# A change to a kernel

A Trainium2 kernel in raw Bass. Each change is traced through the code before it is run; then its result is given, and at the end why.

## The inputs

From the reference program:

~~~python
D_MODEL = 1024
BATCH = 1
SEQ = 512
DEPTH = 1
MIX_WIDTH = D_MODEL
N_BRANCH = 3
CONV_A_K = 3
CONF_K = 31
CHUNK = 128
SGU_HEADS = 8
SGU_HEAD_DIM = MIX_WIDTH // SGU_HEADS
D_FF = 4 * D_MODEL
EPS = 1e-6
IN_COLS = 3 * MIX_WIDTH + 2 * MIX_WIDTH + 2 * MIX_WIDTH + N_BRANCH * D_MODEL
SPLITS = tuple(int(s) for s in np.cumsum([MIX_WIDTH] * 7 + [D_MODEL] * 2))
kernel_name = "hybrid_conv_sgu_gated_block"
_drawn_inputs = setup_inputs
def setup_inputs(seed: int = 0) -> dict:
    key = jax.random.key(seed)
    ks = jax.random.split(key, 24)
    n = jax.random.normal
    f32 = jnp.float32
    def gain(k, shape):
        return 1.0 + 0.05 * n(k, shape, f32)
    return {
        "x": n(ks[0], (BATCH, SEQ, D_MODEL), f32),
        "norm_mix_pre": gain(ks[1], (DEPTH, D_MODEL)),
        "norm_mix_post": gain(ks[2], (DEPTH, D_MODEL)),
        "norm_ffn_pre": gain(ks[3], (DEPTH, D_MODEL)),
        "norm_ffn_post": gain(ks[4], (DEPTH, D_MODEL)),
        "w_in": n(ks[5], (DEPTH, D_MODEL, IN_COLS), f32) * D_MODEL ** -0.5,
        "conv_a_w": n(ks[6], (DEPTH, CONV_A_K, MIX_WIDTH), f32) * CONV_A_K ** -0.5,
        "conf_dw_w": n(ks[7], (DEPTH, CONF_K, MIX_WIDTH), f32) * CONF_K ** -0.5,
        "conf_dw_b": 0.02 * n(ks[8], (DEPTH, MIX_WIDTH), f32),
        "conf_ln_g": gain(ks[9], (DEPTH, MIX_WIDTH)),
        "conf_ln_b": 0.02 * n(ks[10], (DEPTH, MIX_WIDTH), f32),
        "sgu_ln_g": gain(ks[11], (DEPTH, MIX_WIDTH)),
        "sgu_ln_b": 0.02 * n(ks[12], (DEPTH, MIX_WIDTH), f32),
        "sgu_ws": n(ks[13], (DEPTH, SGU_HEADS, CHUNK, CHUNK), f32) * CHUNK ** -0.5,
        "sgu_b": 1.0 + 0.1 * n(ks[14], (DEPTH, SGU_HEADS, CHUNK), f32),
        "w_branch": n(ks[15], (DEPTH, N_BRANCH, MIX_WIDTH, D_MODEL), f32) * MIX_WIDTH ** -0.5,
        "w_out": n(ks[16], (DEPTH, D_MODEL, D_MODEL), f32) * D_MODEL ** -0.5,
        "w_ff1": n(ks[17], (DEPTH, D_MODEL, D_FF), f32) * D_MODEL ** -0.5,
        "w_ff2": n(ks[18], (DEPTH, D_FF, D_MODEL), f32) * D_FF ** -0.5,
    }
def setup_inputs(seed=0):
    import zlib
    import numpy as np
    out = dict(_drawn_inputs(seed))
    spreads = {}
    factors = {'conf_dw_b': 4.471,
     'conf_ln_g': 2.931,
     'conf_ln_b': 8.0,
     'sgu_ln_g': 4.687,
     'sgu_ln_b': 8.0}
    for name, (base, spread) in spreads.items():
        noise = np.random.default_rng([zlib.crc32(name.encode()), seed]).standard_normal(out[name].shape)
        drawn = base * np.exp(spread * noise) if base else spread * noise
        out[name] = __import__('jax').numpy.asarray(drawn.astype(out[name].dtype))
    for name, factor in factors.items():
        out[name] = (out[name] * factor).astype(out[name].dtype)
    return out
~~~

## The kernel

This version passes the check below. Parts that the changes do not touch are left out, as marked.

~~~python
from contextlib import ExitStack
import concourse.bass as bass
from concourse import mybir
F32 = mybir.dt.float32
F32R = mybir.dt.float32r
ALU = mybir.AluOpType
ACT = mybir.ActivationFunctionType
P = 128
D = 1024
SEQ = 512
KT = D // P
CH = SEQ // P
HALF = D // 2
CONV_A = 3
CONF_K = 31
PAD = CONF_K - 1
QUARTERS = 4
EPS = 1e-6
ROOT_D = 32
# ... lines 20 to 29 stand in the diff
COL_LN_G = COL_CONF_B + 1
COL_LN_B = COL_LN_G + 1
COL_SGU_G = COL_LN_B + 1
COL_SGU_B = COL_SGU_G + 1
COLS = COL_SGU_B + 1
ROW_MIX_PRE, ROW_MIX_POST, ROW_FFN_PRE, ROW_FFN_POST = range(4)
U_V = 0
U_MIX = U_V + 2 * CH
# ... lines 38 to 48 left out
SET_OF = {1: "11", 2: "12", 4: "22", 5: "22-21", 3: "21+12-11-22", 6: "21-22-11", 7: "11-21"}
# ... lines 50 to 70 left out
    _, f, product, h = piece_of(u)
# ... lines 72 to 74 left out
def ff_loads(u):
    many = sum(is_loaded(v) for v in earlier_in_slot(u))
# ... lines 77 to 83 left out
def source(u, added=False):
    q, f, product, h = piece_of(u)
# ... lines 86 to 88 left out
    at = 2 * (2 * k_half + n_half) if f == UP else CH * n_half + 2 * k_half
# ... lines 90 to 100 left out
    earlier = sum(2 * is_read(p, n) for p in range(q) for n in ORDER[DOWN])
# ... lines 102 to 108 left out
SQUARES = ((2, 0), (3, 0), (2, 1), (3, 1), (0, 1), (1, 1), (0, 0), (1, 0))
# ... lines 110 to 114 left out
BLOCKS = ((0, 0), (1, 0), (2, 0), (0, 1), (1, 1), (2, 1), (3, 0), (3, 1))
# ... lines 116 to 118 left out
class Count:
    def __init__(self, first, i=None, per=0):
        self.first, self.i, self.per = first, i, per
    def plus(self, n):
        return Count(self.first + n, self.i, self.per)
    def times(self, n, more=0):
        here = n * self.first + more
        return here if self.i is None else self.i * (n * self.per) + here
    @property
    def ring(self):
        return self.first % RING
    @property
    def raw(self):
        return self.first % RAW
# ... lines 133 to 139 stand in the diff
        def sb(name, shape, dt=F32):
            place[name] = -(-nc.sbuf_base // 32) * 32
            return ctx.enter_context(nc.sbuf_tensor(name, shape, dt))
        def over(name, shape, first, skip=0, dt=F32):
            return nc.alloc_sbuf_tensor_at(name, shape, dt, offset=place[first] + 4 * skip)
        def sem(name):
            return ctx.enter_context(nc.semaphore(name))
        raw = sb("raw", [P, RAW, D])
        w_hi = sb("w_hi", [P, RING, D], F32R)
        w_lo = sb("w_lo", [P, RING, D], F32R)
        b_hi = sb("b_hi", [P, KT, SEQ], F32R)
        b_lo = sb("b_lo", [P, KT, SEQ], F32R)
        a_hi = sb("a_hi", [P, KT, SEQ], F32R)
        a_lo = sb("a_lo", [P, KT, SEQ], F32R)
        c_hi = sb("c_hi", [P, KT, SEQ], F32R)
        c_lo = sb("c_lo", [P, KT, SEQ], F32R)
        wide = sb("wide", [P, CH * D])
        by_token = wide[:, :].rearrange("p (c n) -> p c n", c=CH)
# ... lines 158 to 160 left out
        row = [glu_flat[:, n * D:(n + 1) * D] for n in range(3)]
        weighted = glu_flat[:, 3 * D:4 * D]
        nrm = glu_flat[:, 0:KT * SEQ].rearrange("p (k t) -> p k t", k=KT)
        conf_flat = sb("conf", [P, KT * SEQ])
        conf = conf_flat[:, :].rearrange("p (k t) -> p k t", k=KT)
        resid = conf_flat[:, :].rearrange("p (c n) -> p c n", c=CH)
# ... lines 167 to 174 left out
        u_act = sb("u_act", [P, SEQ])
        y_s = sb("y_s", [P, SEQ])
        cols = sb("cols", [P, KT, COLS])
        ident = sb("ident", [P, P])
        mean_of = sb("mean_of", [P, P])
        ones = sb("ones", [P, P], F32R)
        bias = sb("bias", [P, P])
        bn = sb("bn", [P, CH, 2, 6])
        mv = sb("mv", [P, CH, 2])
        v_rstd = sb("v_rstd", [P, 2, CH])
        sumsq = sb("sumsq", [P, 6 * CH])
        meansq = sb("meansq", [P, 4 * CH])
# ... lines 187 to 192 stand in the diff
                 row[0], row[1], raw_d[:, 0, :], raw_d[:, 1, :]]
        def set_over(name, first, skip=0, many=4):
            return over(name, [P, many, CH, HALF_T], first, skip * D, dt=F32R)
        x_plain_hi, x_plain_lo = set_over("x_plain_hi", "b_hi"), set_over("x_plain_lo", "b_lo")
        x_diff_hi, x_diff_lo = set_over("x_diff_hi", "a_hi", 0, 3), set_over("x_diff_lo", "a_lo", 0, 3)
        h_hi, h_lo = set_over("h_hi", "c_hi"), set_over("h_lo", "c_lo")
        h22_hi, h22_lo = set_over("h22_hi", "a_hi", 3, 1), set_over("h22_lo", "a_lo", 3, 1)
# ... lines 200 to 207 left out
        def plain(name, first, skip=0):
            return over(name, [P, CH, HALF_T], first, skip * D)
        x_of = {"11": plain("x11", "b_hi", 3), "12": plain("x12", "b_lo", 3), "21": plain("x21", "y_a"),
                "22-21": plain("x22_21", "conf"), "21-22-11": plain("x_s2", "c_hi", 0),
                "21+12-11-22": plain("x_s4", "c_hi", 1), "11-21": plain("x_s3", "c_hi", 2)}
        h_of = {"22": plain("h22", "duo"), "21": plain("h21", "y_a"), "11": plain("h11", "conf", 0),
                "12": plain("h12", "conf", 1)}
        back = over("back", [P, CH, D], "b_hi")
        end = over("end", [P, 4, D], "b_lo")
        end_row = end[:, 0, :]
        last_weighted = {2: end[:, 1, :], 3: end[:, 2, :], 0: end[:, 3, :], 1: over("end_a", [P, D], "a_hi")}
        raw_loaded = [sem(f"raw_loaded{n}") for n in range(SLOTS)]
        summed = sem("summed")
# ... lines 221 to 227 stand in the diff
        w_hi_ready = sem("w_hi_ready")
        w_lo_ready = sem("w_lo_ready")
        unit_done = sem("unit_done")
        consts_ready = sem("consts_ready")
# ... lines 232 to 234 left out
        rstd_ready = sem("rstd_ready")
        normed = sem("normed")
        turned = sem("turned")
        act_hi_ready = sem("act_hi_ready")
        act_lo_ready = sem("act_lo_ready")
        v_ready = sem("v_ready")
# ... lines 241 to 302 left out
        def block_whole(engine, c, half, before, first_unit):
            if c < CH - 1:
                engine.wait_ge(block_done, before + BLOCKS.index((c, half)) + 1)
            else:
                engine.wait_ge(unit_done, first_unit + CH * (half + 1))
        block = ctx.enter_context(nc.Block())
        @block.sync
        def _(sp):
            def load(unit, slot):
                sp.dma_start(raw[:, slot, :], units_d[unit]).then_inc(raw_loaded[slot], 16)
# ... lines 313 to 327 stand in the diff
                    sp.wait_ge(w_lo_ready, i * RAW + (slot - RAW + 1))
                    load(i * RAW + slot, slot)
            def ff_load(q, f, product):
                for h in range(2):
                    u = ff_unit(q, f, product, h)
                    slot = ff_slot(u)
                    if earlier_in_slot(u) and slot < RAW:
                        sp.wait_ge(summed, sums_beside(q, f, h) - 2)
                    elif earlier_in_slot(u):
                        sp.wait_ge(w_lo_ready, earlier_in_slot(u)[-1] + 1)
                    elif slot < 2:
                        sp.wait_ge(w_lo_ready, u - RAW + 1)
                    elif slot < 4:
                        sp.wait_ge(spatial_done, KT)
                        sp.wait_ge(a_step, 3 * KT)
                        sp.wait_ge(s_step, 3 * KT)
                    elif slot < 6:
                        sp.wait_ge(y_c_lo, KT)
                    elif slot < 8:
                        sp.wait_ge(mixed_in, 4 * CH)
                    else:
                        sp.wait_ge(mixed_kept[CH - 2 + h], 16)
                        sp.wait_ge(sumsq_ready, 4 * CH)
                    sp.dma_start(slots[slot], units_d[source(u)]).then_inc(raw_loaded[slot], 16)
            def side_load(q, f):
                for h in range(2):
                    sp.wait_ge(w_lo_ready, ff_unit(q, f, 1, h) + 1)
# ... lines 355 to 359 left out
            for c in range(CH):
                if c == CH - 1:
                    ff_load(0, UP, 3)
                sp.wait_ge(mixed_in, 4 * c + 4)
                sp.dma_start(kept_d[c * P:(c + 1) * P, :], resid[:, c, :]).then_inc(mixed_kept[c], 16)
            side_load(0, UP)
            def behind_sums(q, f, product):
                u = ff_unit(q, f, product, 1)
                sp.wait_ge(raw_added[ff_slot(u)], sums_in_slot(u))
# ... lines 369 to 387 left out
            sp.wait_ge(unit_done, ff_unit(QUARTERS - 1, UP, 4, 1) + 1)
            for c in range(CH):
                sp.wait_ge(mixed_kept[c], 16)
            sp.dma_start(end_row, rows_d[ROW_FFN_POST:ROW_FFN_POST + 1, :].to_broadcast([P, D])
                         ).then_inc(end_row_loaded, 16)
            sp.dma_start(back[:, :, :], kept_d.rearrange("(c p) n -> p c n", p=P)).then_inc(back_loaded, 16)
            for n, c in enumerate(FINAL):
                for half in range(2):
                    sp.wait_ge(out_ready, 2 * n + half + 1)
                    w = slice(half * HALF, (half + 1) * HALF)
                    sp.dma_start(out_d[c * P:(c + 1) * P, w], by_token[:, c, w]).then_inc(out_stored, 16)
            sp.wait_ge(out_stored, 16 * 2 * CH)
        @block.gpsimd
        def _(pool):
            nc.gpsimd.memset(power[:, :], -0.5).then_inc(consts_ready, 1)
            nc.gpsimd.memset(ident[:, :], 0.0).then_inc(consts_ready, 1)
            nc.gpsimd.memset(mean_of[:, :], 1.0 / D).then_inc(consts_ready, 1)
            nc.gpsimd.memset(ones[:, :].bitcast(F32), 1.0).then_inc(consts_ready, 1)
            pool.wait_ge(consts_ready, 4)
            nc.gpsimd.affine_select(out=ident[:, :], in_=ident[:, :], compare_op=ALU.not_equal,
                                    fill=1.0, base=0, pattern=[[-1, P]],
                                    channel_multiplier=1).then_inc(consts_ready, 1)
            steps = 0
            def inverse_rms(n, column, second=None):
# ... lines 412 to 414 left out
                nc.gpsimd.tensor_scalar(meansq[:, n:n + 1], sumsq[:, column:column + 1], other, EPS,
                                        ALU.add, ALU.add).then_inc(meansq_step, 1)
# ... lines 417 to 434 left out
            nc.gpsimd.tensor_scalar(v_rstd[:, 0, :], mv[:, :, 1], 1.0, EPS, ALU.mult,
                                    ALU.add).then_inc(v_rstd_ready, 1)
# ... lines 437 to 444 left out
            for j in range(KT):
                pool.wait_ge(conf_tap, KT * (N_OWN + N_NEXT) + N_LATE * (j + 1))
                if j == 0:
                    pool.wait_ge(s_step, 3 * KT)
                    nc.gpsimd.tensor_copy(u_act[:, :], conf[:, j, :]).then_inc(chan_sum, 1)
                else:
                    pool.wait_ge(chan_sum, j)
                    nc.gpsimd.tensor_tensor(u_act[:, :], u_act[:, :], conf[:, j, :],
                                            ALU.add).then_inc(chan_sum, 1)
            for j in range(1, KT):
# ... lines 455 to 457 left out
                nc.gpsimd.tensor_tensor(nrm[:, 0, :], nrm[:, 0, :], nrm[:, j, :],
                                        ALU.add).then_inc(sq_sum, 1)
            def add_block(q, f, product, halves=(0, 1)):
                for h in halves:
                    u = ff_unit(q, f, product, h)
                    slot = ff_slot(u)
                    if is_loaded(u):
                        pool.wait_ge(raw_loaded[slot], ff_loads(u))
                    else:
                        pool.wait_ge(w_lo_ready, earlier_in_slot(u)[-1] + 1)
                    pool.dma_start(slots[slot], units_d[source(u, added=True)],
                                   accum_op=ALU.add).then_inc(raw_added[slot], 16)
# ... lines 470 to 490 left out
            for n, c in enumerate(FINAL):
                first = min(SQUARES.index((c, half)) for half in range(2))
                pool.wait_ge(sumsq_ready, 4 * CH + first + 1)
                nc.gpsimd.tensor_scalar(meansq[:, 3 * CH + n:3 * CH + n + 1],
                                        sumsq[:, 4 * CH + first:4 * CH + first + 1], EPS, 0.0,
                                        ALU.add, ALU.add).then_inc(meansq_step, 1)
        @block.scalar
        def _(act):
            def copy_hi(dst, src, scale=1.0):
                return nc.scalar.activation(dst, src, ACT.Copy, scale=scale)
            def split_hi(u, into=None, free=True):
                act.wait_ge(raw_loaded[u.raw], u.loads())
                if free and u.first >= RING:
                    act.wait_ge(unit_done, u.times(1, 1 - RING))
                copy_hi(w_hi[:, u.ring, :] if into is None else into,
                        raw[:, u.raw, :]).then_inc(w_hi_ready, 1)
            def ff_hi(u, into=None, free=True):
                slot = ff_slot(u)
                q, f, product, h = piece_of(u)
                if by_dma(u):
                    act.wait_ge(raw_added[slot], sums_in_slot(u))
                elif product == 7:
                    act.wait_ge(summed, sums_beside(q, f, h))
                else:
                    act.wait_ge(raw_loaded[slot], ff_loads(u))
                if free:
                    act.wait_ge(unit_done, u + 1 - RING)
                copy_hi(w_hi[:, u % RING, :] if into is None else into, slots[slot]).then_inc(w_hi_ready, 1)
            def after(u):
                act.wait_ge(unit_done, u.times(1, 1))
# ... lines 521 to 555 stand in the diff
                if j.first:
                    act.wait_ge(glu_ready, j.times(1))
                nc.scalar.activation(th, ps[:, 0, :], ACT.Tanh, scale=0.5).then_inc(th_ready, 1)
                split_hi(u.plus(RING))
                after(u.plus(1))
                split_hi(u.plus(1 + RING))
                act.wait_ge(cols_scaled, 1)
                act.wait_ge(glu_ready, j.times(1, 1))
                nc.scalar.activation(conf[:, tile, :], glu[:, tile, 0:SEQ], ACT.Identity,
                                     bias=cols[:, tile, COL_CONF_B:COL_CONF_B + 1],
                                     scale=cols[:, tile, COL_CONF:COL_CONF + 1]
# ... lines 567 to 570 left out
                nc.scalar.activation(v_tile[:, :, :], by_token[:, :, bass.ds(j.times(P), P)],
                                     ACT.Copy).then_inc(v_tile_ready, 1)
# ... lines 573 to 575 left out
                nc.scalar.activation(h_copy, ps[:, 2, :], ACT.Copy).then_inc(h_copied, 1)
# ... lines 577 to 582 left out
                nc.scalar.activation(y_a[:, :], prod[:, 0:SEQ], ACT.Copy,
                                     scale=cols[:, tile, COL_A:COL_A + 1]).then_inc(a_tap0, 1)
# ... lines 585 to 587 left out
                copy_hi(b_hi[:, tile, :], y_a[:, :]).then_inc(y_a_hi, 1)
# ... lines 589 to 591 left out
                nc.scalar.activation(u_act[:, :], ps[:, 5, :],
                                     ACT.Gelu_apprx_tanh).then_inc(u_ready, 1)
                split_hi(u.plus(5 + RING))
                act.wait_ge(s_step, j.times(3, 3))
                copy_hi(c_hi[:, tile, :], y_s[:, :]).then_inc(y_s_hi, 1)
# ... lines 597 to 601 left out
            def gate(u, n, b):
# ... lines 603 to 605 left out
                nc.scalar.activation(duo[:, b, :], ps[:, 2 * b, :], ACT.Tanh,
                                     scale=0.5).then_inc(gate_ready, 1)
# ... lines 608 to 619 left out
            for j in range(KT):
                u = Count(U_GATE + 2 * KT + 2 * j)
                gate(u, Count(KT + j), j % 2)
                if j in (2, 3):
                    for t in range(4 * (j - 2), 4 * (j - 1)):
                        act.wait_ge(centred, t + 1)
                        nc.scalar.activation(nrm[:, t, :], conf[:, t, :], ACT.Square).then_inc(squared, 1)
                if j == 5:
                    act.wait_ge(var_step, 2)
                    nc.scalar.activation(y_s[:, :], y_s[:, :], ACT.Sqrt).then_inc(conf_rstd, 1)
                behind_branch(u)
                for t in SILU_TILES.get(j, ()):
                    act.wait_ge(scaled, t + 1)
                    nc.scalar.activation(nrm[:, t, :], conf[:, t, :], ACT.Identity,
                                         bias=cols[:, t, COL_LN_B:COL_LN_B + 1],
                                         scale=cols[:, t, COL_LN_G:COL_LN_G + 1]).then_inc(affine, 1)
                    act.wait_ge(affine, t + 1)
                    nc.scalar.activation(conf[:, t, :], nrm[:, t, :], ACT.Tanh,
                                         scale=0.5).then_inc(silu_th, 1)
                for t in SILU_TILES.get(j, ()):
                    act.wait_ge(silu, t + 1)
                    copy_hi(b_hi[:, t, :], nrm[:, t, :], 0.5).then_inc(y_c_hi, 1)
            act.wait_ge(y_c_lo, KT)
            act.dma_start(resid[:, :, :], x_d.rearrange("(c p) n -> p c n", p=P)).then_inc(x_again, 16)
            for n, r in enumerate((ROW_MIX_POST, ROW_FFN_PRE)):
                act.dma_start(row[n], rows_d[r:r + 1, :].to_broadcast([P, D])).then_inc(rows_again, 16)
            with act.Fori(0, KT // 2) as i:
                for b in range(2):
# ... lines 648 to 652 left out
                    copy_hi(c_hi[:, j.times(1), :], merged[:, j.times(1), :], 0.5).then_inc(merged_hi, 1)
                    split_hi(u.plus(1 + RING))
            for n in range(CH):
                split_hi(Count(U_OUT + CH + n), resident(a_hi, n), free=False)
            def first_ff(units):
                for n in units:
                    act.wait_ge(unit_done, U_OUT + n + 1)
                    ff_hi(U_FF + n, free=False)
            def part(c):
# ... lines 662 to 668 stand in the diff
                        dst = x_of[name][:, :, part(c)]
                        nc.scalar.activation(dst, src, ACT.Copy).then_inc(x_copied, 1)
                        act.wait_ge(x_copied, 2 * c + g + 1)
                        copy_hi(xs_hi[name][:, :, part(c)], dst).then_inc(x_hi_ready, 1)
                    elif g == 0:
                        nc.scalar.activation(x_of["21"][:, :, part(c)], src, ACT.Copy).then_inc(x_copied, 1)
                    else:
                        copy_hi(xs_hi["22"][:, :, part(c)], src).then_inc(x_hi_ready, 1)
                if c >= 2:
# ... lines 678 to 682 left out
                    copy_hi(xs_hi["22-21"][:, :, part(c)], x_of["22-21"][:, :, part(c)]).then_inc(x_hi_ready, 1)
            def x_difference_hi(name, done):
                act.wait_ge(x_diff, done)
                copy_hi(xs_hi[name], x_of[name][:, :, :]).then_inc(x_hi_ready, 1)
# ... lines 687 to 708 left out
            def keep(q, product, name, h=None):
                bank = up_bank(q, product)
                if h is None:
                    dst, src = h_of[name][:, :, :], ps[:, bank:bank + 2, :]
                    src = src.rearrange("p b (e t) -> p (b e) t", e=2)
                else:
                    dst = h_of[name][:, 2 * h:2 * h + 2, :]
                    src = ps[:, bank + h, :].rearrange("p (e t) -> p e t", e=2)
                nc.scalar.activation(dst, src, ACT.Copy).then_inc(kept, 1)
            def rectify(q, n, name, sign):
                h = h_of[name][:, :, :]
                nc.scalar.activation(h, h, ACT.Relu, scale=sign).then_inc(rectified, 1)
                act.wait_ge(rectified, 4 * q + n)
                nc.scalar.activation(h, h, ACT.Square).then_inc(hidden, 1)
            def set_hi(q, name):
                copy_hi(hs_hi[name], h_of[SOURCE[name]][:, :, :]).then_inc(set_hi_ready, 1)
            for q in range(QUARTERS):
# ... lines 726 to 791 left out
                for product in ORDER[DOWN]:
# ... lines 793 to 802 left out
                    for n, (c, half) in enumerate(SQUARES):
# ... lines 804 to 810 left out
                        if (c, 1 - half) in SQUARES[:n]:
# ... lines 812 to 814 left out
                            nc.scalar.activation(rstd[:, last:last + 1], sumsq[:, 4 * CH + n:4 * CH + n + 1],
                                                 ACT.Sqrt, bias=meansq[:, last:last + 1]).then_inc(end_root, 1)
        @block.vector
        def _(dve):
            def lo(dst, src, hi, scale=None):
                if scale is None:
                    return nc.vector.tensor_tensor(dst, src, hi, ALU.subtract)
                return nc.vector.scalar_tensor_tensor(out=dst, in0=src, scalar=scale, in1=hi,
                                                      op0=ALU.mult, op1=ALU.subtract)
            def split_lo(u, into=None, hi=None):
                dve.wait_ge(w_hi_ready, u.times(1, 1))
                lo(w_lo[:, u.ring, :] if into is None else into, raw[:, u.raw, :],
                   w_hi[:, u.ring, :] if hi is None else hi).then_inc(w_lo_ready, 1)
            def ff_lo(u, into=None, hi=None):
                dve.wait_ge(w_hi_ready, u + 1)
                lo(w_lo[:, u % RING, :] if into is None else into, slots[ff_slot(u)],
# ... lines 831 to 854 stand in the diff
            def statistics(half):
                for c in range(CH):
                    dve.wait_ge(v_ready, half * CH + c + 1)
                    nc.vector.bn_stats(bn[:, c, half, :],
                                       by_token[:, c, half * HALF:(half + 1) * HALF]).then_inc(bn_ready, 1)
            for n in range(2 * CH):
# ... lines 861 to 866 stand in the diff
            dve.wait_ge(bn_ready, 2 * CH)
            for c in range(CH):
                nc.vector.bn_aggr(mv[:, c, :], bn[:, c, :, :]).then_inc(bn_ready, 1)
            dve.wait_ge(v_rstd_ready, 2)
            for c in range(CH):
                nc.vector.tensor_scalar(by_token[:, c, :], by_token[:, c, :], mv[:, c, 0:1],
                                        v_rstd[:, 1, c:c + 1], ALU.subtract, ALU.mult).then_inc(v_normed, 1)
# ... lines 874 to 876 left out
            def conf_taps(tile, first, many, before):
                for n in range(many):
# ... lines 879 to 881 left out
                    nc.vector.scalar_tensor_tensor(
                        out=conf[:, tile, :], in0=glu[:, tile, k:k + SEQ],
                        scalar=cols[:, tile, COL_CONF + k:COL_CONF + k + 1], in1=conf[:, tile, :],
                        op0=ALU.mult, op1=ALU.add).then_inc(conf_tap, 1)
            def mix_tile(u, j, b, first):
# ... lines 887 to 908 left out
                nc.vector.scalar_tensor_tensor(out=glu[:, tile, PAD:], in0=th, scalar=1.0,
                                               in1=ps[:, 1, :], op0=ALU.add,
                                               op1=ALU.mult).then_inc(glu_ready, 1)
# ... lines 912 to 919 left out
                nc.vector.tensor_tensor(prod[:, CONV_A - 1:], ps[:, 3, :], h_copy,
                                        ALU.mult).then_inc(prod_ready, 1)
# ... lines 922 to 924 left out
                for k in range(1, CONV_A):
                    if k > 1:
                        dve.wait_ge(a_step, j.times(3, k - 1))
                    nc.vector.scalar_tensor_tensor(
                        out=y_a[:, :], in0=prod[:, k:k + SEQ],
                        scalar=cols[:, tile, COL_A + k:COL_A + k + 1], in1=y_a[:, :],
                        op0=ALU.mult, op1=ALU.add).then_inc(a_step, 1)
                after(u.plus(4))
                dve.wait_ge(a_step, j.times(3, 2))
                nc.vector.tensor_tensor(y_a[:, :], ps[:, 4, :], y_a[:, :], ALU.mult).then_inc(a_step, 1)
# ... lines 935 to 937 left out
                lo(b_lo[:, tile, :], y_a[:, :], b_hi[:, tile, :]).then_inc(y_a_lo, 1)
# ... lines 939 to 941 left out
                nc.vector.scalar_tensor_tensor(out=bias[:, :], in0=ps[:, 7, 0:P],
                                               scalar=cols[:, tile, COL_SGU_B:COL_SGU_B + 1],
                                               in1=bs_row[:, b, :], op0=ALU.mult,
                                               op1=ALU.add).then_inc(s_step, 1)
                dve.wait_ge(s_step, j.times(3, 1))
                by_chunk = "p (c t) -> p c t"
                nc.vector.scalar_tensor_tensor(out=y_s[:, :].rearrange(by_chunk, c=CH),
# ... lines 949 to 951 left out
                                               op0=ALU.mult, op1=ALU.add).then_inc(s_step, 1)
                dve.wait_ge(u_ready, j.times(1, 1))
                dve.wait_ge(s_step, j.times(3, 2))
                nc.vector.tensor_tensor(y_s[:, :], y_s[:, :], u_act[:, :], ALU.mult).then_inc(s_step, 1)
                taps_own(3)
                dve.wait_ge(y_s_hi, j.times(1, 1))
                lo(c_lo[:, tile, :], y_s[:, :], c_hi[:, tile, :]).then_inc(y_s_lo, 1)
            for b in range(2):
                mix_tile(Count(U_MIX + PER_TILE * b), Count(b), b, first=b == 0)
            with dve.Fori(0, KT // 2 - 1) as i:
                for b in range(2):
                    mix_tile(Count(U_MIX + PER_TILE * (2 + b), i, 2 * PER_TILE), Count(2 + b, i, 2), b,
                             first=False)
# ... lines 965 to 1092 left out
            def sum_beside(q, f, h):
                slot = slots[slot_of(f, 7) + h]
# ... lines 1095 to 1097 left out
            def join(q, product, name, h=None):
                bank = up_bank(q, product)
                if h is None:
                    at, src = h_of[name][:, :, :], ps[:, bank:bank + 2, :].rearrange("p b (e t) -> p (b e) t", e=2)
                else:
                    at = h_of[name][:, 2 * h:2 * h + 2, :]
# ... lines 1104 to 1127 left out
            def finish(n, halves=(0, 1)):
                c = FINAL[n]
                scale = rstd[:, 3 * CH + n:3 * CH + n + 1]
# ... lines 1131 to 1134 left out
                for half in halves:
                    nc.vector.scalar_tensor_tensor(out=by_token[:, c, half_of(half)],
# ... lines 1137 to 1139 left out
                                                   op1=ALU.add).then_inc(out_ready, 1)
            for q in range(QUARTERS):
# ... lines 1142 to 1221 left out
                dve.wait_ge(set_lo_ready, len(H_ORDER) * q + 3)
                minus(h_of["11"], h_of["22"], h_of["11"]).then_inc(hidden_diff, 1)
                set_lo(q, "12")
                dve.wait_ge(hidden_diff, 4 * q + 3)
# ... lines 1226 to 1232 stand in the diff
                        add_product(q, product, 0)
                    if product == 3 and q < QUARTERS - 1:
                        sum_beside(q, DOWN, 1)
                    last_set = {1: "21+12-11-22", 2: "21-22-11", 3: "11-21"}.get(product)
# ... lines 1237 to 1277 left out
        def _(pe):
# ... lines 1279 to 1296 left out
            def token_block(c, piece, hi, low, right_hi, right_lo, bank):
                for n in range(2):
                    k = 2 * piece + n
                    t, w = slice(c * P, (c + 1) * P), slice(n * HALF, (n + 1) * HALF)
                    mm = products(bank, hi[:, k, t], low[:, k, t], right_hi[:, w], right_lo[:, w],
                                  k == 0, k == KT - 1)
                return mm
            def token_unit(u, piece, half, hi, low):
                ready(u)
                for c in range(CH):
                    mm = token_block(c, piece, hi, low, w_hi[:, u.ring, :], w_lo[:, u.ring, :],
                                     half * CH + c)
                mm.then_inc(unit_done, 1)
            def turn(n, c, banks):
                pe.wait_ge(normed, n + 1)
                for g in range(2):
                    for k in range(4):
                        at = (4 * g + k) * P
                        mm = nc.tensor.transpose(ps[:, banks + g, k * P:(k + 1) * P],
                                                 by_token[:, c, at:at + P], ident[:, :])
                    mm.then_inc(turned, 1)
            def resident_products(first_unit, hi, low, second_hi, second_lo, before_piece, between):
                for n, piece in BLOCK_PIECES:
                    c, half = BLOCKS[n]
                    u = Count(first_unit + half * CH + piece)
                    if c == 0:
                        ready(u)
                        if half == 0:
                            before_piece(piece)
                    w = ((w_hi[:, u.ring, :], w_lo[:, u.ring, :]) if half == 0 else
                         (resident(second_hi, piece), resident(second_lo, piece)))
                    mm = token_block(c, piece, hi, low, *w, 2 * c + half)
                    if c == CH - 1:
                        mm.then_inc(unit_done, 1)
# ... lines 1331 to 1339 stand in the diff
                                     start=True, stop=True)
# ... lines 1341 to 1358 stand in the diff
                    for n in range(PER_TILE):
                        channel_unit(Count(U_MIX + PER_TILE * b + n, i, 2 * PER_TILE), a_hi, a_lo, n)
                    pe.wait_ge(v_tile_ready, j.times(1, 1))
                    pe.wait_ge(ws_masked, j.times(1, 1))
                    nc.tensor.matmul(ps[:, 7, 0:P], ones[:, :].bitcast(F32), ws_raw[:, b, :], start=True, stop=True)
                    for c in range(CH):
                        mm = nc.tensor.matmul(ps[:, 6, c * P:(c + 1) * P], v_tile[:, c, :],
                                              ws_raw[:, b, :], start=True, stop=True)
                    mm.then_inc(spatial_done, 1)
            def pair(u, hi, low, b, whole=None):
# ... lines 1369 to 1375 left out
            for j in range(KT):
# ... lines 1377 to 1381 left out
                if j == 4:
                    pe.wait_ge(sq_sum, KT - 1)
                    nc.tensor.matmul(ps[:, 5, :], mean_of[:, :], nrm[:, 0, :], start=True,
                                     stop=True).then_inc(stat_done, 1)
            first_gate = Count(U_GATE + 4 * KT)
            channel_unit(first_gate, a_hi, a_lo, 0)
            channel_unit(first_gate.plus(1), b_hi, b_lo, 1, lambda k: pe.wait_ge(y_c_lo, k + 1))
            pair(first_gate.plus(2), b_hi, b_lo, 1)
            with pe.Fori(0, KT // 2 - 1) as i:
                for b in range(2):
                    pair(Count(U_GATE + 4 * KT + 4 + 2 * b, i, 4), b_hi, b_lo, b)
# ... lines 1393 to 1399 stand in the diff
                return product in ON_TOP_OF
            def up_unit(q, product, h, between=None):
                u = ff_unit(q, UP, product, h)
                hi, low = xs_hi[SET_OF[product]], xs_lo[SET_OF[product]]
                ready(Count(u))
                for e in range(2):
                    out = ps[:, up_bank(q, product) + h, e * HALF_T:(e + 1) * HALF_T]
                    free = on(product) or e == 1
                    for k in range(CH):
                        w = slice((CH * e + k) * P, (CH * e + k + 1) * P)
                        nc.tensor.matmul(out, w_hi[:, u % RING, w], hi[:, k, :], start=not free and k == 0,
                                         stop=False, skip_group_check=free)
                        nc.tensor.matmul(out, w_hi[:, u % RING, w], low[:, k, :], start=False, stop=False,
                                         skip_group_check=free)
                        mm = nc.tensor.matmul(out, w_lo[:, u % RING, w], hi[:, k, :], start=False,
                                              stop=k == CH - 1, skip_group_check=free)
                    if e == 0 and between:
                        between()
                mm.then_inc(unit_done, 1)
            def down_tile(q, product, t):
                hi, low = hs_hi[SET_OF[product]], hs_lo[SET_OF[product]]
                again = on(product) or (product == 2 and q > 0)
                at = slice(t * P, (t + 1) * P)
# ... lines 1423 to 1440 left out
            def down_bank_free(q, product, t):
                if product == 5 and t == 0:
                    pe.wait_ge(kept, 5 * q + 5)
                elif product == 1 and t == 0:
                    pe.wait_ge(rectified, 4 * q + 4)
                elif on(product):
                    pe.wait_ge(mlp_sum, sums_after(q, ON_TOP_OF[product], t))
            for q in range(QUARTERS):
                for product in ORDER[UP]:
                    for h in range(2):
# ... lines 1451 to 1457 stand in the diff
                        ready(Count(ff_unit(q, DOWN, product, h)))
                    pe.wait_ge(set_lo_ready, len(H_ORDER) * q + H_ORDER.index(SET_OF[product]) + 1)
                    down_bank_free(q, product, 0)
# ... lines 1461 to 1466 left out
def kernel(x, norm_mix_pre, norm_mix_post, norm_ffn_pre, norm_ffn_post, w_in, conv_a_w, conf_dw_w,
# ... lines 1468 to 1480 left out
        return np.stack([channel_units(p) for p in parts], axis=1).reshape(-1, P, D)
    units = [token_units(s_v), interleave(c_g, c_a, a_h, a_c, a_b, s_u), interleave(g_a, w_branch[0]),
             interleave(g_s, w_branch[2]), interleave(g_c, w_branch[1]), token_units(w_out)]
    for q in range(QUARTERS):
        up = w_ff1[:, q * D:(q + 1) * D].reshape(2, CH, P, 2, 2, 2, P)
        units += [up.transpose(0, 3, 4, 2, 5, 1, 6).reshape(-1, P, D), token_units(w_ff2[q * D:(q + 1) * D])]
    by_channel = np.concatenate([np.asarray(a)[0].reshape(-1, D) for a in
                                 (conv_a_w, conf_dw_w, conf_dw_b, conf_ln_g, conf_ln_b, sgu_ln_g, sgu_ln_b)])
    arrays = {
        "x_in": np.asarray(x)[0],
        "units_in": np.concatenate(units),
        "cols_in": by_channel.reshape(COLS, KT, P).transpose(2, 1, 0),
        "rows_in": np.concatenate([np.asarray(a) for a in
# ... lines 1494 to 1499 stand in the diff
    ins = [nc.dram_tensor(name, a.shape, F32, kind="ExternalInput").ap() for name, a in arrays.items()]
    out = nc.dram_tensor("y_out", (SEQ, D), F32, kind="ExternalOutput").ap()
    build(nc, *ins, out)
    result = run_bass_kernel_spmd(nc, [arrays], core_ids=[0])
    return result.results[0]["y_out"].reshape(1, SEQ, D)
~~~

## The check

Each version is built for the chip and then run in the instruction-level simulator with its race detector on. The run must end, and the outputs must be finite and agree with the reference within bounds. A version can fail by a data race, a semaphore race, a deadlock, NaN or inf, wrong values, a read of memory that it has not written, or a refusal by the build. The simulator fills memory that was never written with NaN and refuses most reads of bytes that still belong to an earlier tile.

## Change 1, to the kernel above

~~~diff
--- before.py
+++ after.py
@@ -20,10 +20,12 @@
 assert ROOT_D ** 2 == D
 RING = 4
 RAW = 2
-WARM, WARM_AGAIN = 20, 6
-V_BLOCKS = ((0, 0), (0, 1), (0, 2), (1, 0), (1, 1), (1, 2), (0, 3), (1, 3), (2, 0), (2, 1), (2, 2), (2, 3),
+WARM, WARM_AGAIN = 6, 6
+V_BLOCKS = ((0, 0), (0, 1), (1, 0), (1, 1), (0, 2), (1, 2), (2, 0), (2, 1), (0, 3), (1, 3), (2, 2), (2, 3),
             (3, 0), (3, 1), (3, 2), (3, 3))
-V_TURNS = {(0, 1): 1, (1, 2): 2, (2, 1): 3}
+V_TURNS = {(0, 0): 1, (1, 1): 2, (2, 1): 3}
+V_SCALES = (3, 1)
+A_BLOCKS = {3: (0,), 4: (1,), 5: (2, 3)}
 COL_A = 0
 COL_CONF = COL_A + CONV_A
 COL_CONF_B = COL_CONF + CONF_K
@@ -133,7 +135,7 @@
     def loads(self):
         here = 16 * (self.first // RAW + 1)
         return here if self.i is None else self.i * (16 * self.per // RAW) + here
-def build(nc, x_d, units_d, cols_d, rows_d, ws_d, bs_d, out_d):
+def build(nc, x_d, units_d, cols_d, rows_d, ws_d, bs_d, norm_d, out_d):
     kept_d = nc.dram_tensor("mixed_kept", (SEQ, D), F32, kind="Internal").ap()
     with ExitStack() as ctx:
         place = {}
@@ -187,6 +189,8 @@
         rstd = sb("rstd", [P, 4 * CH])
         power = sb("power", [P, CH])
         ps = ctx.enter_context(nc.psum_tensor("ps", [P, 8, 512], F32))
+        norm_cols = bias[:, 0:KT]
+        plain_x = nrm
         raw_v = over("raw_v", [P, 2, D], "v_tile")
         raw_d = over("raw_d", [P, 2, D], "conf", 2 * D)
         slots = [raw[:, 0, :], raw[:, 1, :], raw_v[:, 0, :], raw_v[:, 1, :], weighted, row[2],
@@ -221,7 +225,15 @@
         raw_added = [sem(f"raw_added{n}") for n in range(SLOTS)]
         x_loaded = [sem(f"x_loaded{n}") for n in range(CH)]
         x_again = sem("x_again")
-        rows_loaded = sem("rows_loaded")
+        norm_loaded = sem("norm_loaded")
+        x_turned_ready = sem("x_turned_ready")
+        scales_ready = sem("scales_ready")
+        scales_spread = sem("scales_spread")
+        scales_kept = sem("scales_kept")
+        x_summed = sem("x_summed")
+        x_scaled = sem("x_scaled")
+        a_hi_ready = sem("a_hi_ready")
+        a_lo_ready = sem("a_lo_ready")
         rows_again = sem("rows_again")
         cols_loaded = sem("cols_loaded")
         spatial_loaded = [sem(f"spatial_loaded{n}") for n in range(2)]
@@ -313,15 +325,16 @@
             def x_load(c):
                 sp.dma_start(resid[:, c, :], x_d[c * P:(c + 1) * P, :]).then_inc(x_loaded[c], 16)
             x_load(0)
-            sp.dma_start(row[0], rows_d[ROW_MIX_PRE:ROW_MIX_PRE + 1, :].to_broadcast([P, D])
-                         ).then_inc(rows_loaded, 16)
+            sp.dma_start(norm_cols, norm_d).then_inc(norm_loaded, 16)
             for slot in range(RAW):
                 load(slot, slot)
             x_load(1)
+            x_load(2)
             for slot in range(RAW):
                 sp.wait_ge(w_lo_ready, slot + 1)
                 load(RAW + slot, slot)
-                x_load(2 + slot)
+                if slot == 0:
+                    x_load(3)
             sp.dma_start(cols[:, :, :], cols_d).then_inc(cols_loaded, 16)
             with sp.Fori(2, U_FF // RAW) as i:
                 for slot in range(RAW):
@@ -521,35 +534,50 @@
             def sum_squares(n, src, dump):
                 nc.scalar.activation(dump, src, ACT.Square, scale=1 / ROOT_D,
                                      accum_out=sumsq[:, n:n + 1]).then_inc(sumsq_ready, 1)
-            def turned_hi(n, c, dst, banks):
-                for g in range(2):
-                    act.wait_ge(turned, 2 * n + g + 1)
-                    copy_hi(dst[:, 4 * g:4 * g + 4, c * P:(c + 1) * P],
-                            ps[:, banks + g, :].rearrange("p (k t) -> p k t", k=4)
-                            ).then_inc(act_hi_ready, 1)
-            for c in range(CH):
+            def turned_hi(c, first, many):
+                for k in range(first, first + many):
+                    act.wait_ge(x_turned_ready, KT * c + 4 * (k // 4 + 1))
+                    nc.scalar.activation(c_hi[:, k, c * P:(c + 1) * P],
+                                         ps[:, 2 * c + k // 4, k % 4 * P:(k % 4 + 1) * P], ACT.Copy,
+                                         scale=norm_cols[:, k:k + 1]).then_inc(act_hi_ready, 1)
+            def squares(c):
                 act.wait_ge(x_loaded[c], 16)
-                sum_squares(c, resid[:, c, :].rearrange("p (b n) -> p b n", b=2),
-                            ps[:, 2 * c:2 * c + 2, :])
-                if c == 0:
-                    split_hi(Count(0))
-                elif c < CH - 1:
-                    split_hi(Count(c + 1))
-                    turned_hi(c, c, a_hi, 2 * c)
-                if c == 0:
-                    turned_hi(0, 0, a_hi, 0)
-                    split_hi(Count(1))
-            turned_hi(CH - 1, CH - 1, a_hi, 2 * (CH - 1))
+                act.wait_ge(x_turned_ready, KT * (c + 1))
+                sum_squares(c, resid[:, c, :], resid[:, c, :])
+            act.wait_ge(norm_loaded, 16)
+            turned_hi(0, 0, 4)
+            split_hi(Count(0))
+            turned_hi(0, 4, 4)
+            split_hi(Count(1))
+            turned_hi(1, 0, KT)
+            split_hi(Count(2))
+            squares(0)
+            turned_hi(2, 0, KT)
+            split_hi(Count(3))
+            squares(1)
+            squares(2)
+            turned_hi(3, 0, KT)
+            squares(3)
+            act.wait_ge(scales_spread, 1)
+            nc.scalar.activation(u_act[:, :], ps[:, CH, :], ACT.Copy).then_inc(scales_kept, 1)
+            def a_hi_block(m):
+                at = slice(2 * m, 2 * m + 2)
+                act.wait_ge(x_scaled, m + 1)
+                copy_hi(a_hi[:, at, :], plain_x[:, at, :]).then_inc(a_hi_ready, 1)
             for n in range(2 * CH):
                 u = Count(U_V + n)
                 after(u)
+                if n == CH - 1:
+                    act.wait_ge(rstd_ready, CH)
                 if n % CH == CH - 1:
                     half = n // CH
                     for c in range(CH):
                         nc.scalar.activation(by_token[:, c, half * HALF:(half + 1) * HALF],
-                                             ps[:, half * CH + c, :],
-                                             ACT.Gelu_apprx_tanh).then_inc(v_ready, 1)
+                                             ps[:, half * CH + c, :], ACT.Gelu_apprx_tanh,
+                                             scale=rstd[:, c:c + 1]).then_inc(v_ready, 1)
                 split_hi(u.plus(RING))
+                for m in A_BLOCKS.get(n, ()):
+                    a_hi_block(m)
             def mix_tile(u, j, b):
                 tile = j.times(1)
                 after(u)
@@ -662,7 +690,7 @@
                 return slice(c % 2 * P, (c % 2 + 1) * P)
             def x_turned(c):
                 for g in range(2):
-                    act.wait_ge(turned, 2 * (CH + c) + g + 1)
+                    act.wait_ge(turned, 2 * c + g + 1)
                     src = ps[:, 2 * c + g, :].rearrange("p (k t) -> p k t", k=CH)
                     if c < 2:
                         name = ("11", "12")[g]
@@ -831,24 +859,38 @@
                    w_hi[:, u % RING, :] if hi is None else hi).then_inc(w_lo_ready, 1)
             def after(u):
                 dve.wait_ge(unit_done, u.times(1, 1))
-            def turned_lo(n, c, hi, dst, banks):
-                for g in range(2):
-                    dve.wait_ge(act_hi_ready, 2 * n + g + 1)
-                    lo(dst[:, 4 * g:4 * g + 4, c * P:(c + 1) * P],
-                       ps[:, banks + g, :].rearrange("p (k t) -> p k t", k=4),
-                       hi[:, 4 * g:4 * g + 4, c * P:(c + 1) * P]).then_inc(act_lo_ready, 1)
-            dve.wait_ge(rows_loaded, 16)
+            def turned_lo(c, first, many):
+                for k in range(first, first + many):
+                    dve.wait_ge(act_hi_ready, KT * c + 4 * (k // 4 + 1))
+                    t = slice(c * P, (c + 1) * P)
+                    lo(c_lo[:, k, t], ps[:, 2 * c + k // 4, k % 4 * P:(k % 4 + 1) * P], c_hi[:, k, t],
+                       norm_cols[:, k:k + 1]).then_inc(act_lo_ready, 1)
+            dve.wait_ge(norm_loaded, 16)
+            turned_lo(0, 0, 4)
+            split_lo(Count(0))
+            turned_lo(0, 4, 4)
+            split_lo(Count(1))
+            for c in range(1, CH):
+                turned_lo(c, 0, KT)
+                if c < CH - 1:
+                    split_lo(Count(c + 1))
+            dve.wait_ge(consts_ready, 5)
             for c in range(CH):
-                dve.wait_ge(x_loaded[c], 16)
                 dve.wait_ge(rstd_ready, c + 1)
-                nc.vector.scalar_tensor_tensor(out=by_token[:, c, :], in0=resid[:, c, :],
-                                               scalar=rstd[:, c:c + 1], in1=row[0], op0=ALU.mult,
-                                               op1=ALU.mult).then_inc(normed, 1)
-                if c < CH - 1:
-                    split_lo(Count(c + 1 if c else 0))
-                turned_lo(c, c, a_hi, a_lo, 2 * c)
-                if c == 0:
-                    split_lo(Count(1))
+                nc.vector.tensor_scalar(y_s[:, c * P:(c + 1) * P], ident[:, :], rstd[:, c:c + 1], None,
+                                        ALU.mult).then_inc(scales_ready, 1)
+            def scaled_block(m):
+                at = slice(2 * m, 2 * m + 2)
+                nc.vector.tensor_tensor(plain_x[:, at, :], c_hi[:, at, :], c_lo[:, at, :],
+                                        ALU.add).then_inc(x_summed, 1)
+                dve.wait_ge(x_summed, m + 1)
+                nc.vector.tensor_tensor(plain_x[:, at, :], plain_x[:, at, :],
+                                        u_act[:, :].unsqueeze(1).to_broadcast([P, 2, SEQ]),
+                                        ALU.mult).then_inc(x_scaled, 1)
+            def a_lo_block(m):
+                at = slice(2 * m, 2 * m + 2)
+                dve.wait_ge(a_hi_ready, m + 1)
+                lo(a_lo[:, at, :], plain_x[:, at, :], a_hi[:, at, :]).then_inc(a_lo_ready, 1)
             dve.wait_ge(cols_loaded, 16)
             taps = cols[:, :, COL_CONF:COL_CONF + CONF_K]
             nc.vector.tensor_scalar(taps, taps, 0.5, None, ALU.mult).then_inc(cols_scaled, 1)
@@ -861,6 +903,13 @@
                 u = Count(U_V + n)
                 after(u)
                 split_lo(u.plus(RING))
+                if n == CH - 1:
+                    dve.wait_ge(act_lo_ready, CH * KT)
+                    dve.wait_ge(scales_kept, 1)
+                for m in A_BLOCKS.get(n - 1, ()):
+                    a_lo_block(m)
+                for m in A_BLOCKS.get(n, ()):
+                    scaled_block(m)
                 if n == CH:
                     statistics(0)
             statistics(1)
@@ -1226,7 +1275,7 @@
                 dve.wait_ge(set_lo_ready, len(H_ORDER) * q + 4)
                 minus(h_of["12"], h_of["11"], h_of["12"]).then_inc(hidden_diff, 1)
                 if q == 0:
-                    dve.wait_ge(turned, 4 * CH)
+                    dve.wait_ge(turned, 2 * CH)
                 for n, product in enumerate(ORDER[DOWN]):
                     dve.wait_ge(tile_done, len(ORDER[DOWN]) * q + n + 1)
                     if is_read(q, product) and product != 5:
@@ -1331,9 +1380,15 @@
                     elif piece == CH - 1:
                         mm.then_inc(block_done, 1)
                     between(n, piece)
+            def turn_x(c):
+                pe.wait_ge(x_loaded[c], 16)
+                for k in range(KT):
+                    nc.tensor.transpose(ps[:, 2 * c + k // 4, k % 4 * P:(k % 4 + 1) * P],
+                                        resid[:, c, k * P:(k + 1) * P], ident[:, :]
+                                        ).then_inc(x_turned_ready, 1)
             def s_v_block(c, n):
                 u = Count(U_V + n)
-                return token_block(c, n, a_hi, a_lo, w_hi[:, u.ring, :], w_lo[:, u.ring, :], c)
+                return token_block(c, n, c_hi, c_lo, w_hi[:, u.ring, :], w_lo[:, u.ring, :], c)
             def keep_warm(many):
                 for _ in range(many):
                     nc.tensor.matmul(ps[:, 7, :], ones[:, :], ones[:, :].unsqueeze(1).to_broadcast([P, CH, P]),
@@ -1341,18 +1396,24 @@
             pe.wait_ge(consts_ready, 4)
             keep_warm(WARM)
             pe.wait_ge(consts_ready, 5)
-            turn(0, 0, 0)
+            turn_x(0)
             keep_warm(WARM_AGAIN)
             for c, n in V_BLOCKS:
-                pe.wait_ge(act_lo_ready, 2 * c + n // 2 + 1)
+                pe.wait_ge(act_lo_ready, max(KT * c + 2 * n + 2, 4))
                 ready(Count(U_V + n))
                 mm = s_v_block(c, n)
                 if c == CH - 1:
                     mm.then_inc(unit_done, 1)
                 if (c, n) in V_TURNS:
-                    turn(V_TURNS[c, n], V_TURNS[c, n], 2 * V_TURNS[c, n])
+                    turn_x(V_TURNS[c, n])
+                if (c, n) == V_SCALES:
+                    pe.wait_ge(scales_ready, CH)
+                    nc.tensor.matmul(ps[:, CH, :], ones[:, :].bitcast(F32), y_s[:, :], start=True,
+                                     stop=True).then_inc(scales_spread, 1)
+            pe.wait_ge(scales_kept, 1)
             for n in range(CH, 2 * CH):
-                token_unit(Count(U_V + n), n % CH, n // CH, a_hi, a_lo)
+                token_unit(Count(U_V + n), n % CH, n // CH, c_hi, c_lo)
+            pe.wait_ge(a_lo_ready, KT // 2)
             with pe.Fori(0, KT // 2) as i:
                 for b in range(2):
                     j = Count(b, i, 2)
@@ -1393,7 +1454,7 @@
             def turn_between(n, piece):
                 for c in range(CH - 1):
                     if (n, piece) == (BLOCKS.index((c, 1)) + 2, 1):
-                        turn(CH + c, c, 2 * c)
+                        turn(c, c, 2 * c)
             resident_products(U_OUT, c_hi, c_lo, a_hi, a_lo,
                               lambda piece: pe.wait_ge(merged_lo, 2 * piece + 2), turn_between)
             def on(product):
@@ -1451,7 +1512,7 @@
                         if q == 0 and h == 0:
                             pe.wait_ge(x_lo_ready, X_DONE[SET_OF[product]])
                         up_bank_free(q, product, h)
-                        up_unit(q, product, h, (lambda: turn(2 * CH - 1, CH - 1, 2 * (CH - 1)))
+                        up_unit(q, product, h, (lambda: turn(CH - 1, CH - 1, 2 * (CH - 1)))
                                 if (q, product, h) == (0, 2, 0) else None)
                 for product in ORDER[DOWN]:
                     for h in range(2):
@@ -1494,6 +1555,7 @@
                                    (norm_mix_pre, norm_mix_post, norm_ffn_pre, norm_ffn_post)]),
         "ws_in": np.asarray(sgu_ws)[0].transpose(0, 2, 1),
         "bs_in": np.asarray(sgu_b)[0],
+        "norm_in": np.asarray(norm_mix_pre)[0].reshape(KT, P).T,
     }
     arrays = {name: np.ascontiguousarray(a) for name, a in arrays.items()}
     nc = bacc.Bacc("TRN2", target_bir_lowering=False, num_devices=1)
~~~

### Trace

1. Hunks in order.
 - Constants: `WARM` 20 to 6, `V_BLOCKS` reordered, `V_TURNS` moved, `V_SCALES` and `A_BLOCKS` added.
 - `build` takes `norm_d`; `norm_cols` is `bias[:, 0:KT]`, `plain_x` is `nrm`, which lies in `glu_flat`.
 - Semaphores: `rows_loaded` removed; nine added.
 - sync: row load replaced by `norm_d`; `x_load` moved.
 - scalar: `turned_hi` per k into `c_hi`, `squares` in place on `resid`, `u_act` from bank 4, Gelu scaled by `rstd`, `a_hi_block`.
 - scalar, `x_turned`: index 2*c+g+1.
 - vector: `turned_lo` into `c_lo`, the `y_s` diagonal, `scaled_block`, `a_lo_block`; later `turned` wait is 2*CH.
 - tensor: `turn_x`, V products from `c_hi`/`c_lo`, spread matmul in bank 4, wait on `a_lo_ready`; `turn` renumbered.
 - kernel: `norm_in` array added last.

2. Host array. `reshape(KT, P).T` gives `norm_cols[p, k]` = gain of channel 128k+p. A transpose of `resid[:, c, k*P:(k+1)*P]` puts channel 128k+p on partition p. The gains match. `norm_in` follows `bs_in`, as `norm_d` follows `bs_d` in the signature.

3. First trips, in search of a deadlock. PE: `turn_x(0)` waits `x_loaded[0]`, then makes `x_turned_ready` 8. ACT `turned_hi(0,0,4)` waits 4 and brings `act_hi_ready` to 4. DVE `turned_lo(0,0,4)` waits 4 and brings `act_lo_ready` to 4. ACT `split_hi(0)`, DVE `split_lo(0)`. PE block (0,0) waits max(2,4)=4 and weight unit 0, then runs `turn_x(1)`.
 ACT meanwhile does k 4–7, `split_hi(1)`, then `turned_hi(1,...)`, whose transposes need only block (0,0). `split_hi(2)` needs unit 2 in raw slot 0, loaded after `w_lo_ready` 1, already met.

4. Middle. `turn_x(2)` follows (1,1), which waits `act_lo_ready` 12 and unit 1. DVE reaches 12 after `split_lo(1)` from `turned_hi(1)`, all earlier in ACT's stream. `turn_x(3)` follows (2,1), preceded by (0,2) and (1,2), which use unit 2: DVE issues `split_lo(2)` after `turned_lo(1)`, and ACT gave `split_hi(2)` before `squares(0)`. (2,1) waits 20, from `turned_hi(2)`. ACT's `squares(2)` waits 24, met by `turn_x(2)`. `x_load(3)` needs only `w_lo_ready` 1. Units 3 and after: `split_hi(3)` precedes `squares(1)`, and DVE `split_lo(3)` follows `turned_lo(2)`. No cycle.

5. Scales. PE at (3,1) waits `scales_ready` 4; DVE waits `rstd_ready` c+1, from the pool after ACT's `squares`. `squares(3)` waits 32, and `turn_x(3)` came before (3,1). ACT then waits `scales_spread`, which PE gives without needing later ACT work. The pool's `inverse_rms` callers are left out; columns 0–3 and `sumsq_ready` still count four increments in order.

6. Could PSUM banks collide? Transposes of chunk c fill banks 2c and 2c+1. ACT reads a bank only after its four transposes, while PE writes the other bank. DVE waits for all four ACT reads of the bank (`KT * c + 4 * (k // 4 + 1)`). V block c writes bank c:
 - bank 0 at (0,0): reads finished at `act_lo_ready` 4, awaited by max(...,4).
 - bank 1 at (1,0): waits 10, reads finished at 8.
 - bank 2 at (2,0): waits 18, finished at 12.
 - bank 3 at (3,0): waits 26, finished at 16.
 - bank 4 spread: (3,1) waits 28, finished at 20.
 The Trainium skill says any two engines on one bank and quadrant collide; each pair here is separated by a wait. `keep_warm` writes bank 7 before `turn_x(3)`, on the same PE queue.
 Banks 4–7 are next written by units 4–7, after `scales_kept`; the last DVE read is awaited as 32 at (3,3).

7. Accumulation. Banks 0–3 hold one open group each; `V_BLOCKS` lists all 16 pairs, with n ascending for each c. No transpose lands in bank c after its group opens: `turn_x(1)` is in banks 2,3 before (2,0) opens bank 2. `start` on the spread in bank 4 closes at once. `unit_done` is raised for c=3 in order n=0..3.

8. Values. `c_hi + c_lo` is g·x transposed to the precision of the split. V before Gelu is `rstd[token]` times the product; `scale=rstd[:, c:c+1]` is per partition, the partition being the token in bank c. ACT waits `rstd_ready` 4 at n=3, before the first Gelu. The diagonal `y_s[p, c*P+t]` = ident·rstd, summed over partitions by ones, gives rstd of every token in all partitions. `scaled_block` multiplies by that row broadcast over two k. The result equals the old normalized `a`.

9. In-place `squares`: does anything still need `resid`? PE has finished (`x_turned_ready` KT*(c+1)); the old DVE read is removed; `x_again` reloads later. The old accumulation scale stays. The next ACT write of `conf` comes after the `rstd_ready` wait, which follows these squares.

10. Loop with blocks. DVE n=3: waits 32 and `scales_kept`, scaled 0. n=4: a_lo 0 (`a_hi_ready` 1 from ACT n=3), scaled 1. n=5: a_lo 1, scaled 2 and 3. n=6: a_lo 2 and 3; `a_lo_ready` 4. ACT n=3,4,5 waits `x_scaled` 1, 2, 3–4. At n=3 ACT's `split_hi(7)` precedes its block, and DVE's `split_lo(7)` precedes scaled 0, so neither waits in a circle. PE's `a_lo_ready` wait follows unit 7; DVE n=6 needs only `unit_done` 7. Closed.

11. Reuse of borrowed buffers. `bias` is rewritten by DVE in `mix_tile`; ACT's gain reads ended by `act_hi_ready` 32, seen by DVE. `u_act` is rewritten by ACT only after `x_scaled` 4. `y_s` is rewritten by DVE after `scales_kept`, hence after PE's read. `c_hi` is rewritten by ACT in the mix after units that follow V on PE and after DVE's sums.
 `plain_x` is read by ACT until `a_hi_ready` 4, which DVE awaits before any later `glu` write. The clearing of the `glu` padding is in left-out lines; where it stands cannot be settled. The old row also covered the padding of the first two tiles, so a clear before the old normalization was not possible there, but other tiles' padding is now covered too.

12. Renumbered counts. The four old `normed` and eight `turned` increments are gone; `turn(c, ...)` waits c+1, `x_turned` waits 2c+g+1, and the final wait is 8. The increments of the later normalization are in left-out lines; any hidden absolute wait on `normed` would matter, but none is printed.

13. Operands. Copy with a column `scale` is used already for `y_a`; a column scalar in `scalar_tensor_tensor` is used for `conf`. DVE takes one PSUM input (`ps`) plus SBUF `c_hi`. The Trainium skill limits a VectorE instruction to one PSUM tensor input and asks two SBUF inputs to start in one quadrant; both hold. Ones as fp32 against an fp32 operand is the form of the bank 7 matmul. No SBUF is added.

14. Forecast: the counts, banks and values all close. The riskiest access is `plain_x` over `glu_flat`, closed against ACT's reads for the printed writers by `dve.wait_ge(a_hi_ready, m + 1)`; the unseen padding clear and unseen `normed` waits leave a remainder. The version is expected to pass.

Verdict before the run: it passes the check (chance of passing: 83 in 100).

### Result

The version passed the check.

## Why change 1 passed

A near version failed with a data race:

~~~text
PsumBankConflict: PSUM bank conflict (core 0): Activation READ(ps) and the earlier PE WRITE(ps) both use PSUM bank 0, partitions 0-31, and nothing orders them: the earlier instruction is PE instruction #10 and engine Activation is only synchronized with PE instructions through #7.
Prior Instruction I-4590 :  PE Matmult out=[dt.float32@ps_set+384:[[4096, 128], [1, 128]]] in=[dt.float32@ident_set:[[128, 128], [1, 128]], dt.float32@conf_set+384:[[4096, 128], [1, 128]]] start_tensor_calc=True stop_tensor_calc=True is_transpose=True tile_size=(128, 128) tile_position=(0, 0)  update:S[x_turned_ready]++1
[cut]
~~~

From that version to this one:

~~~diff
--- before.py
+++ after.py
@@ -537,5 +537,5 @@
             def turned_hi(c, first, many):
                 for k in range(first, first + many):
-                    act.wait_ge(x_turned_ready, KT * c + k + 1)
+                    act.wait_ge(x_turned_ready, KT * c + 4 * (k // 4 + 1))
                     nc.scalar.activation(c_hi[:, k, c * P:(c + 1) * P],
                                          ps[:, 2 * c + k // 4, k % 4 * P:(k % 4 + 1) * P], ACT.Copy,
@@ -862,5 +862,5 @@
             def turned_lo(c, first, many):
                 for k in range(first, first + many):
-                    dve.wait_ge(act_hi_ready, KT * c + k + 1)
+                    dve.wait_ge(act_hi_ready, KT * c + 4 * (k // 4 + 1))
                     t = slice(c * P, (c + 1) * P)
                     lo(c_lo[:, k, t], ps[:, 2 * c + k // 4, k % 4 * P:(k % 4 + 1) * P], c_hi[:, k, t],
~~~

The place most easily broken is the handover of a PSUM bank between the transposes and their readers. `turn_x` puts four transposes in each bank, at `ps[:, 2 * c + k // 4, k % 4 * P:...]`, and each one increments `x_turned_ready`. ACT and then DVE read the same bank in 128-column pieces.

The passing lines wait for the whole bank: `act.wait_ge(x_turned_ready, KT * c + 4 * (k // 4 + 1))` and `dve.wait_ge(act_hi_ready, KT * c + 4 * (k // 4 + 1))`. For chunk 0 the first ACT read waits for 4, and the first DVE read waits for four ACT reads.

The near version waited `KT * c + k + 1`. Its message names a PE transpose at `ps_set+384`, the fourth piece of bank 0, against an ACT read of bank 0, with ACT "only synchronized with PE instructions through #7" while the transpose is #10. Six `WARM` matmuls, #1 to #6 if counted from 1, make #7 the first transpose, so the read is likely that of k = 0. Bytes did not overlap; the bank did.

The rule comes from the message and the Trainium skill's PSUM page: two engines may not use one bank and quadrant at once, even at disjoint columns. The DVE wait guards ACT against DVE likewise; the message shown does not report that pair.

On a chip. No chip run of this version is shown, and a pass in the simulator leaves that open.

The trace in hindsight. The forecast was right. Step 6 decided it: it tested both waits by bank and then V's and the spread matmul's reuse of banks.

Step 12's "none is printed" holds only beside the wait it had already counted: `turn` prints `pe.wait_ge(normed, n + 1)`, and the change lowers its argument from `CH + c` to `c` to match the four removed increments.

Steps 5 and 11 left the pool's `inverse_rms` and the padding clear to left-out lines; the pass settles both for the simulator.

To carry over. When a per-bank PSUM handover is split into per-piece increments, check that each reader on another engine waits for the last write to the whole bank in the quadrants it reads, not only for its own columns.
